# A change to a kernel

A Trainium2 kernel in raw Bass. Each change is traced through the code before it is run; then its result is given, and at the end why.

## The inputs

From the reference program:

~~~python
D_MODEL = 1024
BATCH = 1
SEQ = 1024
DEPTH = 2
N_MIXERS = 3
EPS = 1e-6
NEG_BIG = -1e30
POOL_WINDOWS = (2, 4, 8, 16)
POOL_WIDTH = 2 * D_MODEL
POOL_GROUP = POOL_WIDTH // len(POOL_WINDOWS)
ATT_GROUPS = ((128, 1), (512, 4), (2048, 16))
ATT_HEAD_DIM = 128
ATT_HEADS = D_MODEL // ATT_HEAD_DIM
ATT_WIDTH = ATT_HEADS * ATT_HEAD_DIM
ROPE_DIM = ATT_HEAD_DIM // 4
ROPE_THETA = 500000.0
RET_HEADS = 4
RET_QK_DIM = D_MODEL // RET_HEADS
RET_V_DIM = 2 * D_MODEL // RET_HEADS
RET_QK = RET_HEADS * RET_QK_DIM
RET_V = RET_HEADS * RET_V_DIM
RET_CHUNK = 128
RET_THETA = 10000.0
RET_DECAY_BASE = 5.0
N_POOL_LAYERS = len(range(0, DEPTH, N_MIXERS))
N_ATT_LAYERS = len(range(1, DEPTH, N_MIXERS))
N_RET_LAYERS = len(range(2, DEPTH, N_MIXERS))
kernel_name = "hybrid_pool_dilattn_retention_encoder"
F32 = jnp.float32
_drawn_inputs = setup_inputs
def setup_inputs(seed: int = 0) -> dict:
    key = jax.random.key(seed)
    ks = jax.random.split(key, 20)
    n_g = len(ATT_GROUPS)
    def dense(k, shape, fan_in):
        return jax.random.normal(k, shape, F32) * (fan_in ** -0.5)
    def gain(k, shape):
        return 1.0 + 0.02 * jax.random.normal(k, shape, F32)
    x = jax.random.normal(ks[0], (BATCH, SEQ, D_MODEL), F32)
    pool_norm = gain(ks[1], (N_POOL_LAYERS, D_MODEL))
    pool_w_in = dense(ks[2], (N_POOL_LAYERS, D_MODEL, 2 * POOL_WIDTH), D_MODEL)
    pool_w_group = dense(ks[3], (N_POOL_LAYERS, len(POOL_WINDOWS), POOL_GROUP, POOL_GROUP), POOL_GROUP)
    pool_scale = gain(ks[4], (N_POOL_LAYERS, POOL_WIDTH))
    pool_w_out = dense(ks[5], (N_POOL_LAYERS, POOL_WIDTH, D_MODEL), POOL_WIDTH)
    att_norm = gain(ks[6], (N_ATT_LAYERS, D_MODEL))
    att_w_in = dense(ks[7], (N_ATT_LAYERS, D_MODEL, 3 * n_g * ATT_WIDTH + ATT_WIDTH), D_MODEL)
    att_q_norm = gain(ks[8], (N_ATT_LAYERS, n_g, ATT_HEAD_DIM))
    att_k_norm = gain(ks[9], (N_ATT_LAYERS, n_g, ATT_HEAD_DIM))
    att_w_out = dense(ks[10], (N_ATT_LAYERS, ATT_WIDTH, D_MODEL), ATT_WIDTH)
    ret_norm = gain(ks[11], (N_RET_LAYERS, D_MODEL))
    ret_w_in = dense(ks[12], (N_RET_LAYERS, D_MODEL, 4 * RET_QK + 2 * RET_V), D_MODEL)
    ret_decay = (RET_DECAY_BASE + jnp.arange(RET_HEADS, dtype=F32))[None, None, :] \
        + 0.1 * jax.random.normal(ks[13], (N_RET_LAYERS, 2, RET_HEADS), F32)
    ret_w_out = dense(ks[14], (N_RET_LAYERS, RET_V, D_MODEL), RET_V)
    return {"x": x,
            "pool_norm": pool_norm, "pool_w_in": pool_w_in, "pool_w_group": pool_w_group,
            "pool_scale": pool_scale, "pool_w_out": pool_w_out,
            "att_norm": att_norm, "att_w_in": att_w_in, "att_q_norm": att_q_norm,
            "att_k_norm": att_k_norm, "att_w_out": att_w_out,
            "ret_norm": ret_norm, "ret_w_in": ret_w_in, "ret_decay": ret_decay, "ret_w_out": ret_w_out}
def setup_inputs(seed=0):
    import zlib
    import numpy as np
    out = dict(_drawn_inputs(seed))
    spreads = {}
    factors = {'pool_norm': 3.948,
     'pool_scale': 6.204,
     'att_norm': 8.0,
     'att_q_norm': 8.0,
     'att_k_norm': 8.0}
    for name, (base, spread) in spreads.items():
        noise = np.random.default_rng([zlib.crc32(name.encode()), seed]).standard_normal(out[name].shape)
        drawn = base * np.exp(spread * noise) if base else spread * noise
        out[name] = __import__('jax').numpy.asarray(drawn.astype(out[name].dtype))
    for name, factor in factors.items():
        out[name] = (out[name] * factor).astype(out[name].dtype)
    return out
~~~

## The kernel

This version passes the check below. Parts that the changes do not touch are left out, as marked.

~~~python
from contextlib import ExitStack
import concourse.bass as bass
from concourse import mybir
F32 = mybir.dt.float32
F32R = mybir.dt.float32r
I32 = mybir.dt.int32
ALU = mybir.AluOpType
ACT = mybir.ActivationFunctionType
AX_X = mybir.AxisListType.X
P = 128
EPS = 1e-6
ROPE = 32
SIDE = 64
STRIDE = (1, 4, 8)
WINDOWS = (2, 4, 8, 16)
PAD = 8
def encoder_program(nc, x, pool_norm, pool_w_in, pool_w_group, pool_scale, pool_w_out, att_norm, att_w_in,
                    att_q_norm, att_k_norm, att_w_out, ident_d, mask0_d, mask1_d, mask2_d, cos_d, sin_d,
                    edge_d, out):
    T, D = x.shape[1], x.shape[2]
    TB, KD = T // P, D // P
    PW = pool_w_out.shape[1]
    NG = len(WINDOWS)
    GB = PW // NG // P
    HD = P
    H = D // HD
    NA = len(STRIDE)
    HALF = 4
# ... lines 29 to 31 left out
    NCHUNK = (H // HALF) * NA
    Q, K, V = range(3)
    PARTS = (K, V, Q)
# ... lines 35 to 46 left out
    unit_of = {}
    def add(key, src, k, n):
        unit_of[key] = len(units)
# ... lines 50 to 71 left out
    UNITS0 = len(units)
# ... lines 73 to 83 left out
    NU = len(units)
    R0, R1, RAW = 4, 6, 2
    def slot(u):
        return u % R0 if u < UNITS0 else (u - UNITS0) % R1
    ctx = ExitStack()
    with ctx:
# ... lines 90 to 92 left out
        def sem(name):
            if name not in sems:
                sems[name] = ctx.enter_context(nc.semaphore(name))
            return sems[name]
        hTh = sb("hTh", [P, KD, TPAD], F32R)
        hTl = sb("hTl", [P, KD, TPAD], F32R)
        raw = sb("raw", [P, RAW, 1024], F32)
        ident = sb("ident", [P, P], F32)
        zero = sb("zero", [P, 1], F32)
# ... lines 102 to 107 left out
        with ExitStack() as l0:
            diff = sb("diff", [P, 2, GB, T], F32R, l0)
            diffh, diffl = diff[:, 0], diff[:, 1]
            w0 = sb("w0", [P, R0, 2, 1024], F32R, l0)
# ... lines 112 to 118 left out
        with ExitStack() as l1:
            w1 = sb("w1", [P, R1, 2, 1024], F32R, l1)
# ... lines 121 to 157 left out
        pair = [ctx.enter_context(nc.psum_tensor(f"pair{i}", [P, 1024], F32)) for i in range(4)]
        def bank(i):
            return pair[i // 2][:, 512 * (i % 2):512 * (i % 2) + 512]
        def wview(u, lo):
            src, k, n = units[u]
            t = w0 if u < UNITS0 else w1
# ... lines 164 to 170 stand in the diff
        xt_done, hhi_done, hlo_done, hpad_done = sem("xt_done"), sem("hhi_done"), sem("hlo_done"), sem("hpad_done")
        u_done, g_done, m_done, o_done = sem("u_done"), sem("g_done"), sem("m_done"), sem("o_done")
        u_copied, d_ready, dhi_done, diff_done = sem("u_copied"), sem("d_ready"), sem("dhi_done"), sem("diff_done")
        silu_done, z_ready, zhi_done, z_done, o_added = (sem("silu_done"), sem("z_ready"), sem("zhi_done"),
                                                         sem("z_done"), sem("o_added"))
        x1_out = sem("x1_out")
        acon_in, kpad_set, wcol_set = sem("acon_in"), sem("kpad_set"), sem("wcol_set")
        proj_done, qsq_done = sem("proj_done"), sem("qsq_done")
        qn_done, rope_done, qt_done, qkT_done, v_done = (sem("qn_done"), sem("rope_done"), sem("qt_done"),
                                                         sem("qkT_done"), sem("v_done"))
        s_done, masked, p_done, ptr_done, pt_ready, pv_done, u_evac = (
            sem("s_done"), sem("masked"), sem("p_done"), sem("ptr_done"), sem("pt_ready"), sem("pv_done"),
            sem("u_evac"))
        u_out = [sem("u_out0"), sem("u_out1")]
        stT_done, st_evac, st_out = sem("stT_done"), sem("st_evac"), sem("st_out")
        f_in, f_sub, f_exp, f_ready, f_out = sem("f_in"), sem("f_sub"), sem("f_exp"), sem("f_ready"), sem("f_out")
        uf_in, merged, o_out = [sem("uf_in0"), sem("uf_in1")], sem("merged"), sem("o_out")
        o_in = [sem(f"o_in{i}") for i in range(HALF)]
        yg_done, ysilu_done, y_ready, yhi_done, y_done = (sem("yg_done"), sem("ysilu_done"), sem("y_ready"),
                                                          sem("yhi_done"), sem("y_done"))
        z1_done, out_ready = sem("z1_done"), sem("out_ready")
        x1_in = [sem(f"x1_in{i}") for i in range(3)]
        out_sent = [sem(f"out_sent{i}") for i in range(3)]
        dve_step, table_loaded = sem("dve_step"), sem("table_loaded")
# ... lines 195 to 208 left out
        before = {}
# ... lines 210 to 223 left out
        def unit_released(u):
            key = key_of[u]
            kind, g = key[0], key[1]
            if kind == "U":
                return u_done, GB * g + key[2] + 1
            if kind == "G":
                return g_done, GB * g + key[2] + 1
            if kind == "M":
                return m_done, GB * g + 2 * key[2] + 2
            if kind == "O":
                return o_done, 2 * TB * g + TB * key[2] + TB
            if kind == "Y":
                return yg_done, g + 1
            n, i = (3 * g + PARTS.index(key[2]), key[3]) if kind == "A" else (3 * NCHUNK + g, key[2])
            if i < 3:
                return w_used, 3 * n + i + 1
            return (proj_done, TB * (n + 1)) if kind == "A" else (z1_done, TB * (g + 1))
# ... lines 241 to 258 left out
        def tile_at(t):
            return t // (3 * TB), PARTS[t // TB % 3], t % TB
        FIRST = (0, 1, 3, 4, 5, 6, 7)
        LEAD = 5
# ... lines 263 to 271 left out
        NT = NCHUNK * 3 * TB
        def attended(t):
            t -= 2
            if 0 <= t < NT and tile_at(t)[1] == Q:
                return TB * (t // (3 * TB)) + t % TB
            return None
        def slots(t):
            a, z = attended(t), attended(t - 1)
            for i in range(4):
                s = 4 * a + i if a is not None else None
                if s is not None:
                    first = 4 * TB * (a // TB)
                    yield s, s - 1 if s > first else None, s - 2 if s > first + 1 else None
                elif z is not None and i < 2:
                    yield None, 4 * z + 3 if i == 0 else None, 4 * z + 2 + i
                else:
# ... lines 288 to 294 stand in the diff
        merge_at = {v_steps[i]: m for m, i in enumerate((2, 5, TB, TB + 3, TB + 6, 2 * TB, 2 * TB + 3, 2 * TB + 6))}
# ... lines 296 to 302 left out
        def _(sp):
            def load_stats(half, groups):
                for g in groups:
                    sp.wait_ge(st_out, 16 * 2 * (NA * half + g + 1))
                    for s, t in enumerate((fm, fden)):
# ... lines 308 to 311 left out
                        for h in range(HALF):
                            src = st_d[g, s, HALF * half + h].rearrange("(r t j) -> t r j", r=STRIDE[g], t=TB)
                            dst = t[TB * h:TB * h + TB, g, :].rearrange("p (r j) -> p r j", r=STRIDE[g])
                            sp.dma_start(dst, src).then_inc(f_in, 16)
            def store_factors(half):
                sp.wait_ge(f_ready, half + 1)
# ... lines 318 to 320 left out
                sp.wait_ge(f_out, 16 * NA * (half + 1))
            def load_outputs(m):
                h, hf = m // 2, m % 2
                buf, arrived, _ = merge_buffer(m)
# ... lines 325 to 329 left out
                elif m == H:
                    for i in range(2):
                        sp.wait_ge(u_out[i], 16 * NCHUNK * TB // 2)
                elif m == H + 1:
                    sp.wait_ge(st_out, 16 * 2 * NCHUNK)
                else:
                    sp.wait_ge(merged, m - 1)
                for g in range(NA):
                    r = STRIDE[g]
                    src = u_d[g, h].rearrange("e (r f j) -> e r f j", r=r, f=2)[:, :, hf, :]
                    sp.dma_start(buf[:, g, :].rearrange("p (r j) -> p r j", r=r), src).then_inc(arrived, 16)
            def load_factors(m):
                h, hf = m // 2, m % 2
                buf, arrived, _ = merge_buffer(m)
                sp.dma_start(buf[:, NA:2 * NA, :],
                             f_d[:, h, 512 * hf:512 * hf + 512].unsqueeze(0).to_broadcast([P, NA, 512])).then_inc(arrived, 16)
# ... lines 346 to 348 left out
            def store_merged(m):
                h, hf = m // 2, m % 2
                sp.wait_ge(merged, m + 1)
                sp.dma_start(o_d[h, :, 512 * hf:512 * hf + 512], uf[:, 0, :]).then_inc(o_out, 16)
# ... lines 353 to 355 left out
            for u, (src, k, n) in enumerate(units):
# ... lines 357 to 363 stand in the diff
                    load_stats(0, range(NA))
                    store_factors(0)
                    load_merge(0)
                elif key == ("A", NA, Q, 1):
                    exchange(0)
                elif key == ("A", NA, Q, 3):
                    exchange(1)
                elif key == ("A", NA + 1, V, 3):
                    exchange(2)
                elif key == ("A", NA + 1, Q, 1):
                    exchange(3)
                elif key == ("A", NA + 1, Q, 3):
                    exchange(4)
                elif key == ("A", NA + 2, V, 3):
                    exchange(5)
                elif key == ("A", NA + 2, Q, 1):
                    exchange(6)
                elif key == ("A", NA + 2, Q, 3):
# ... lines 382 to 388 stand in the diff
                    store_factors(1)
                    load_factors(H)
# ... lines 391 to 427 stand in the diff
                nc.tensor.matmul(out, lh, rh, start=first, stop=False)
                nc.tensor.matmul(out, lh, rl, start=False, stop=False)
                return nc.tensor.matmul(out, ll, rh, start=False, stop=last)
            def transpose_x(layer, tb):
                n = layer * TB + tb
# ... lines 433 to 435 left out
                elif layer:
                    pe.wait_ge(*released(before["x"]))
                buf = (bufU, bufS)[tb % 2]
                for kd in range(KD):
                    last = nc.tensor.transpose(pair[3][:, kd * P:kd * P + P], buf[:, kd * P:kd * P + P], ident[:, :])
                last.then_inc(xt_done, 1)
            def features_by_tokens(u, pr, kdn, rh, rl, col=0):
                wh, wl = wview(u, False), wview(u, True)
                for kd in range(kdn):
                    for hf in range(2):
                        last = three(pair[pr][:, 512 * hf:512 * hf + 512], wh[:, kd, col:col + P],
                                     wl[:, kd, col:col + P], rh(kd, hf), rl(kd, hf), kd == 0, kd == kdn - 1)
                return last
# ... lines 449 to 453 left out
            for q in range(4):
                quarter = slice(256 * q, 256 * q + 256)
                for c in range(3):
# ... lines 457 to 463 stand in the diff
                                     hTl[:, kd, quarter], kd == 0, kd == KD - 1)
                    if q == 3:
                        last.then_inc(u_done, 1)
                    elif c < 2:
                        transpose_x(0, 2 * q + 2 + c)
            def output_part(g, po, tb, i):
                u, pr = unit_of[("O", g, po, i)], pair_of[("O", g, po, tb)]
                for hf in range(2):
                    features = slice(512 * hf, 512 * hf + 512)
                    last = three(pair[pr][:, features], zh[:, i, P * tb:P * tb + P], zl[:, i, P * tb:P * tb + P],
                                 wview(u, False)[:, 0, features], wview(u, True)[:, 0, features], i == 0, i == 1)
                return last
            X_AFTER = (3, 4, 5, 7)
            for n, job in enumerate(jobs):
# ... lines 478 to 481 left out
                kind, g = job[0], job[1]
# ... lines 483 to 495 stand in the diff
                else:
# ... lines 497 to 509 stand in the diff
                    output_part(g, po, tb, 1).then_inc(o_done, 1)
                    if (g, po) == (NG - 1, 1) and tb in X_AFTER:
                        transpose_x(1, X_AFTER.index(tb))
            def project(t, i):
                c, part, b = tile_at(t)
                u = unit_of[("A", c, part, i)]
                if i == 0 and t == TB:
                    pe.wait_ge(hpad_done, 2)
                if i == 0 and bank_before(t) >= 0:
                    cc, pp_, bb = tile_at(bank_before(t))
                    if pp_ == V:
                        pe.wait_ge(v_done, TB * cc + bb + 1)
# ... lines 522 to 528 stand in the diff
                                 wview(u, False)[:, k, :], wview(u, True)[:, k, :], kd == 0, kd == KD - 1)
                if i == 3:
                    last.then_inc(proj_done, 1)
                elif b == TB - 1:
                    last.then_inc(w_used, 1)
# ... lines 534 to 540 stand in the diff
                    last = three(bank(hf), wh[:, kd, :], wl[:, kd, :], tok(hTh)(kd, hf), tok(hTl)(kd, hf),
                                 kd == 0, kd == KD - 1)
                if (hf, i) == (1, 3):
                    last.then_inc(yg_done, 1)
            def transpose_qk(t):
                c, part, b = tile_at(t)
                n = qk_number(c, part, b)
# ... lines 548 to 550 left out
                if part == K and b == 1 and c:
                    pe.wait_ge(st_evac, c)
                for h in range(HALF):
                    last = nc.tensor.transpose(bank(2)[:, P * h:P * h + P], qn[:, n % 2, P * h:P * h + P], ident[:, :])
                last.then_inc(qt_done, 1)
            def scores(n):
                c, h, b = block_at(n)
                pe.wait_ge(qkT_done, qk_number(c, Q, b) + 1)
# ... lines 559 to 563 left out
            def transpose_p(n):
# ... lines 565 to 568 left out
                for i in range(key_cols(c % NA, b)[1] // P):
                    last = nc.tensor.transpose(bank(3 + n % 2)[:, P * i:P * i + P], pp[:, n % 2, P * i:P * i + P],
                                               ident[:, :])
                last.then_inc(ptr_done, 1)
            def values(n):
# ... lines 574 to 580 left out
                for i, v in enumerate(vb):
                    last = nc.tensor.matmul(bank(7)[:, P * h:P * h + P], vv[:, v, HD * h:HD * h + HD],
# ... lines 583 to 590 left out
            for t in range(TB // 2, NT + 3):
                for i, (s, tp, pv) in enumerate(slots(t)):
# ... lines 593 to 600 left out
                    if s is not None:
                        scores(s)
                    if tp is not None:
                        transpose_p(tp)
                    if pv is not None:
                        values(pv)
                if attended(t) is None and attended(t - 1) is not None:
                    pe.wait_ge(qkT_done, qk_number(*tile_at(min(t - 2, NT - 1))) + 1)
                    nc.tensor.transpose(bank(2)[0:2 * HALF * TB, 0:P],
                                        stat[:, :, :, :].rearrange("p s h b -> p (s h b)"),
                                        ident[:, :]).then_inc(stT_done, 1)
                if 1 <= t <= NT and tile_at(t - 1)[1] == Q:
# ... lines 613 to 619 stand in the diff
                    pe.wait_ge(u_evac, NCHUNK * TB)
                elif h > 3:
                    pe.wait_ge(ysilu_done, h - 3)
                last = features_by_tokens(u, h % 4, KD, tok(hTh), tok(hTl))
                last.then_inc(yg_done, 1)
            def project_out(n, hh):
                hf, tb = n // TB, n % TB
# ... lines 627 to 633 stand in the diff
                    last.then_inc(z1_done, 1)
                elif tb == TB - 1 and k:
                    last.then_inc(w_used, 1)
# ... lines 637 to 647 left out
        def _(dve):
            steps = [0]
            def link(ins):
                steps[0] += 1
                ins.then_inc(dve_step, 1)
                dve.wait_ge(dve_step, steps[0])
            def root_guess(v, y):
                link(nc.vector.tensor_scalar(y.bitcast(I32), v.bitcast(I32), -0.5, float(0x5F3759DF),
                                             ALU.mult, ALU.add))
            def newton(v, t, y, steps):
                for _ in range(steps):
# ... lines 659 to 664 stand in the diff
                    dve.wait_ge(o_done, n + 1)
                    nc.vector.tensor_tensor(xs[:, tb, :], pair[pair_of[("O", g, po, tb)]][:, :], xs[:, tb, :],
                                            ALU.add).then_inc(o_added, 1)
            def norm_x(layer):
                def lows(tb):
                    n = layer * TB + tb
                    dve.wait_ge(hhi_done, n + 1)
                    nc.vector.tensor_tensor(hTl[:, :, P * tb:P * tb + P],
                                            pair[3][:, :].rearrange("p (k c) -> p k c", k=KD),
                                            hTh[:, :, P * tb:P * tb + P].bitcast(F32), ALU.subtract).then_inc(hlo_done, 1)
                def roots(first, end):
                    dve.wait_ge(sq_done, layer * TB + end)
# ... lines 677 to 680 left out
                def scale(tb):
                    if tb >= 2:
                        dve.wait_ge(xt_done, layer * TB + tb - 1)
# ... lines 684 to 686 left out
                def add(*tbs):
# ... lines 688 to 690 left out
                dve.wait_ge(nw_in, 16 * (layer + 1))
# ... lines 692 to 721 left out
            def pool_block(g, c):
# ... lines 723 to 726 left out
                while k < w:
                    ext = w // 2 - k
                    lo, num = PAD - ext, T + 2 * ext
                    s = max(k // 2, 1)
                    a, b = (-1, 0) if k == 1 else (-s, s)
                    link(nc.vector.tensor_tensor(dst[:, lo:lo + num], src[:, lo + a:lo + a + num],
                                                 src[:, lo + b:lo + b + num], ALU.add))
                    src, dst, k = dst, src, 2 * k
                ends = src[:, PAD:PAD + T].rearrange("p (a b) -> p a b", b=8)[:, 0:TB * 16:TB * 16 - 1, :]
                link(nc.vector.tensor_tensor(ends, ends, edge[:, g, :, :], ALU.mult))
# ... lines 737 to 742 stand in the diff
                if w >= 8:
                    link(nc.vector.memset(bufU[:, 0:PAD], 0.0))
                    link(nc.vector.memset(bufU[:, PAD + T:], 0.0))
            def z_block(g, c):
                n = GB * g + c
                dve.wait_ge(silu_done, n + 1)
                dve.wait_ge(m_done, n + 1)
# ... lines 750 to 755 stand in the diff
            dve.wait_ge(xt_done, TB)
            link(nc.vector.memset(bufU[:, 0:PAD], 0.0))
            link(nc.vector.memset(bufU[:, PAD + T:], 0.0))
            for g in range(NG):
# ... lines 760 to 772 stand in the diff
            dve.wait_ge(xn_done, 2 * TB)
# ... lines 774 to 776 left out
            def fold(g, part):
                i = NA * (part == K) + g
                hr = ROPE // 2
                w = wrow[:, i, :].unsqueeze(1)
                nc.vector.tensor_tensor(cosw[:, :, :], cosb[:, g, :, :], w.to_broadcast([P, TB, ROPE]), ALU.mult)
                nc.vector.tensor_tensor(sinw[:, :, 0:hr], sinb[:, g, :, 0:hr],
                                        w[:, :, hr:].to_broadcast([P, TB, hr]), ALU.mult)
                link(nc.vector.tensor_tensor(sinw[:, :, hr:], sinb[:, g, :, hr:],
                                             w[:, :, 0:hr].to_broadcast([P, TB, hr]), ALU.mult))
# ... lines 786 to 834 left out
            def factors(half):
# ... lines 836 to 848 left out
                for g in range(NA):
                    last = nc.vector.tensor_tensor(natural(fden[:, g, :], g), grouped(fm, g), natural(ftot, g),
                                                   ALU.mult)
                last.then_inc(f_ready, 1)
            def merge(m):
# ... lines 854 to 865 left out
                link(nc.vector.tensor_tensor(buf[:, NA, :], buf[:, NA, :], buf[:, NA + 1, :], ALU.add))
                nc.vector.tensor_tensor(out, buf[:, NA, :], buf[:, NA + 2, :], ALU.add).then_inc(merged, 1)
            for t in range(NT + 3):
                c, part, b = tile_at(t - 1) if 1 <= t <= NT else (0, V, 1)
                stages = []
                if part != V:
                    if b == 0:
                        fold(c % NA, part)
                    stages = [mean_square, inverse_root, norm_and_rotate]
                for i, (s, tp, pv) in enumerate(slots(t)):
                    if s is not None:
                        row_max(s)
                    if tp is not None:
# ... lines 879 to 889 stand in the diff
                dve.wait_ge(u_out[i], 16 * NCHUNK * TB // 2)
            for h in range(H):
# ... lines 892 to 904 left out
                for hf in range(2):
                    tok_half = slice(512 * hf, 512 * hf + 512)
# ... lines 907 to 914 stand in the diff
        @block.scalar
        def _(act):
            act.dma_start(xs[:, 0, :], x2[0:P, :]).then_inc(xin[0], 16)
            act.dma_start(bufG[:, :], pool_norm[0:1, :].to_broadcast([P, D])).then_inc(nw_in, 16)
# ... lines 919 to 923 left out
            act.dma_start(edge[:, :, :, :].rearrange("p g a b -> p (g a b)"),
                          edge_d.to_broadcast([P, NG * 16])).then_inc(const_in, 16)
            def load_tables():
# ... lines 927 to 930 left out
                for k, w in enumerate((att_q_norm, att_k_norm)):
                    act.dma_start(wr[:, k], w[0:1, :, 0:ROPE].to_broadcast([P, NA, ROPE])).then_inc(acon_in, 16)
                    act.dma_start(wc[:, k], w[0, :, ROPE:HD].rearrange("g e -> e g"),
                                  allow_slow_non_contiguous=True).then_inc(acon_in, 16)
# ... lines 935 to 940 stand in the diff
                    act.wait_ge(xt_done, n + 1)
                    nc.scalar.activation(hTh[:, :, P * tb:P * tb + P],
                                         pair[3][:, :].rearrange("p (k c) -> p k c", k=KD),
                                         ACT.Copy).then_inc(hhi_done, 1)
                def square(tb):
                    n = layer * TB + tb
                    if layer == 0:
# ... lines 948 to 950 left out
                    else:
                        act.wait_ge(o_added, 2 * TB * NG - TB + tb + 1)
                        act.dma_start(x1_d[P * tb:P * tb + P, :], xs[:, tb, :]).then_inc(x1_out, 16)
                        if tb == 6:
                            act.wait_ge(o_added, 2 * TB * NG)
                            load_tables()
                    if n:
# ... lines 958 to 972 stand in the diff
                for tb in range(4, TB):
                    highs(tb)
                if layer == 1:
                    act.wait_ge(hhi_done, TB + 1)
                    nc.scalar.activation(hTh[:, :, T:TPAD], hTh[:, :, 0:SIDE].bitcast(F32),
                                         ACT.Copy).then_inc(hpad_done, 1)
            act.wait_ge(zero_set, 1)
            nc.scalar.activation(squares[:, 0:1], zero[:, :], ACT.Square).then_inc(table_loaded, 1)
            act.wait_ge(table_loaded, 1)
            norm_x(0)
            for g in range(NG):
                for c in range(GB):
                    n = GB * g + c
# ... lines 986 to 988 left out
                    else:
# ... lines 990 to 1000 stand in the diff
                    if n == 0:
                        act.wait_ge(xn_done, TB)
# ... lines 1003 to 1012 stand in the diff
            act.wait_ge(x1_out, 16 * TB)
# ... lines 1014 to 1016 left out
            def square(t):
                n = qk_number(*tile_at(t))
# ... lines 1019 to 1022 left out
            def take_qk(t):
                c, part, b = tile_at(t)
# ... lines 1025 to 1037 left out
            def take_v(t):
                c, part, b = tile_at(t)
# ... lines 1040 to 1049 left out
            def take_u(a):
# ... lines 1051 to 1054 left out
                nc.scalar.activation(uo[:, a % 2, :, :], bank(7).rearrange("p (h t) -> p h t", h=HALF),
                                     ACT.Copy).then_inc(u_evac, 1)
# ... lines 1057 to 1060 left out
            def take_stat(c):
# ... lines 1062 to 1064 left out
                nc.scalar.activation(statT[:, :], bank(2)[0:2 * HALF * TB, 0:P], ACT.Copy).then_inc(st_evac, 1)
# ... lines 1066 to 1073 left out
            for t in range(NT + 3):
                if 2 <= t <= NT + 1 and tile_at(t - 2)[1] == Q:
                    take_qk(t - 2)
                part = tile_at(t - 1)[1] if 1 <= t <= NT else None
                if part == V:
# ... lines 1079 to 1104 stand in the diff
            act.wait_ge(o_out, 16 * H)
            for h in range(HALF):
# ... lines 1107 to 1114 left out
            for h in range(H):
# ... lines 1116 to 1119 left out
                        load_x1(n)
                nc.scalar.activation(gate[:, h, :], pair[h % 4][:, :], ACT.Silu).then_inc(ysilu_done, 1)
# ... lines 1122 to 1133 stand in the diff
        "att_q_norm", "att_k_norm", "att_w_out"]
# ... lines 1135 to 1175 left out
~~~

## The check

Each version is built for the chip and then run in the instruction-level simulator with its race detector on. The run must end, and the outputs must be finite and agree with the reference within bounds. A version can fail by a data race, a semaphore race, a deadlock, NaN or inf, wrong values, a read of memory that it has not written, or a refusal by the build. The simulator fills memory that was never written with NaN and refuses most reads of bytes that still belong to an earlier tile. The race detector takes semaphore waits and drains, with what follows from them, as order. Queue order serves between TensorE's matmuls and transposes, except in the row-tile case below; on another engine it does not order a compute instruction's write after an earlier compute instruction's read, whatever the distance. It also counts as data races, when nothing orders them, two engines on one PSUM bank and 32-partition quadrant, reads included; two matmuls from different row tiles of one tiling mode into one bank and quadrant; and two Pool instructions in which different Q7 cores both read or both write the same 16 partitions, the cores being counted from each operand's start partition. A wait on an engine's compute instruction covers its earlier compute instructions. Most reads of SBUF or PSUM bytes last written under another tensor's name are refused, padding included.

## Change 1, to the kernel above

~~~diff
--- before.py
+++ after.py
@@ -164,7 +164,7 @@
             return t[:, slot(u), 1 if lo else 0, :].rearrange("p (k c) -> p k c", k=k)
         xin = [sem(f"xin{i}") for i in range(TB)]
         raw_in = [sem(f"raw_in{i}") for i in range(RAW)]
-        w_hi, w_hi_act, w_lo, w_used = sem("w_hi"), sem("w_hi_act"), sem("w_lo"), sem("w_used")
+        w_hi, w_lo, w_lo_pool, w_used = sem("w_hi"), sem("w_lo"), sem("w_lo_pool"), sem("w_used")
         const_in, ident_in, zero_set = sem("const_in"), sem("ident_in"), sem("zero_set")
         nw_in = sem("nw_in")
         sq_done, xn_done = sem("sq_done"), sem("xn_done")
@@ -288,7 +288,24 @@
                     yield None, None, None
         def block_at(n):
             return n // (HALF * TB), n % HALF, n // HALF % TB
-        act_units = [unit_of[("A", c, part, 3)] for c in range(NCHUNK) for part in PARTS if c or part == Q]
+        POOL_UNITS = [*range(4), *range(UNITS0, UNITS0 + 4)]
+        def lo_ready(u):
+            if u in POOL_UNITS:
+                return w_lo_pool, POOL_UNITS.index(u) + 1
+            return w_lo, u + 1 - sum(v < u for v in POOL_UNITS)
+        def hi_view(u):
+            return (w0 if u < UNITS0 else w1)[:, slot(u), 0, :]
+        def lo_view(u):
+            return (w0 if u < UNITS0 else w1)[:, slot(u), 1, :]
+        def after(key):
+            return unit_of[key] + R0
+        def next_part(t):
+            return (t // TB + 1) * 4 + UNITS0
+        def early_split(t):
+            steps = (3, 4) if t < TB else (3, 5)
+            return next_part(t) + steps.index(t % TB) if t < NT and t % TB in steps else None
+        def late_split(t):
+            return t == LEAD if t < TB else t < NT and t % TB == TB - 1
         block = ctx.enter_context(nc.Block())
         v_steps = [t + 1 for t in range(NT // 2, NT) if tile_at(t)[1] == V]
         factor_step = v_steps[0]
@@ -357,7 +374,7 @@
                 if u == 0:
                     sp.wait_ge(xin[0], 16)
                 if u >= RAW:
-                    sp.wait_ge(w_lo, u - RAW + 1)
+                    sp.wait_ge(*lo_ready(u - RAW))
                 sp.dma_start(raw[:, u % RAW, :].rearrange("p (k c) -> p k c", k=k), src).then_inc(raw_in[u % RAW], 16)
                 key = key_of[u]
                 if key == ("A", NA, V, 3):
@@ -382,7 +399,7 @@
                     store_merged(H - 1)
                     sp.wait_ge(o_out, 16 * H)
                     load_stats(1, (0, 1))
-                elif key == ("Y", 5):
+                elif key == ("Y", 7):
                     load_stats(1, (2,))
                     load_outputs(H)
                     load_outputs(H + 1)
@@ -391,37 +408,20 @@
                     load_factors(H + 1)
                     load_merge(H + 2)
                     load_merge(H + 3)
-                elif key == ("Y", 6):
+                elif key == ("Z", 0, 0):
                     load_merge(H + 4)
                     load_merge(H + 5)
-                elif key == ("Y", 7):
+                elif key == ("Z", 0, 1):
                     load_merge(H + 6)
                     load_merge(H + 7)
         @block.gpsimd
         def _(pool):
             nc.gpsimd.memset(zero[:, :], 0.0).then_inc(zero_set, 1)
             pool.wait_ge(zero_set, 1)
-            for u in range(NU):
-                pool.wait_ge(raw_in[u % RAW], 16 * (u // RAW + 1))
-                if u < UNITS0:
-                    if u >= R0:
-                        pool.wait_ge(*unit_released(u - R0))
-                elif u < UNITS0 + R1:
-                    if u < UNITS0 + 4:
-                        pool.wait_ge(m_done, GB * NG)
-                    else:
-                        pool.wait_ge(*unit_released(UNITS0 - 1))
-                else:
-                    pool.wait_ge(*unit_released(u - R1))
-                w = w0 if u < UNITS0 else w1
-                hi, lo = w[:, slot(u), 0, :], w[:, slot(u), 1, :]
-                r = raw[:, u % RAW, :]
-                if u in act_units:
-                    pool.wait_ge(w_hi_act, act_units.index(u) + 1)
-                else:
-                    nc.gpsimd.tensor_tensor(hi, r, zero[:, 0:1].to_broadcast([P, 1024]), ALU.add).then_inc(w_hi, 1)
-                    pool.wait_ge(w_hi, u + 1 - sum(a < u for a in act_units))
-                nc.gpsimd.tensor_tensor(lo, r, hi.bitcast(F32), ALU.subtract).then_inc(w_lo, 1)
+            for u in POOL_UNITS:
+                pool.wait_ge(w_hi, u + 1)
+                nc.gpsimd.tensor_tensor(lo_view(u), raw[:, u % RAW, :], hi_view(u).bitcast(F32),
+                                        ALU.subtract).then_inc(w_lo_pool, 1)
         @block.tensor
         def _(pe):
             def three(out, lh, ll, rh, rl, first, last):
@@ -457,7 +457,7 @@
                     if c == 0:
                         pe.wait_ge(hlo_done, 2 * q + 2)
                     if q == 0:
-                        pe.wait_ge(w_lo, c + 1)
+                        pe.wait_ge(*lo_ready(c))
                     wh, wl = wview(unit_of[("U", 0, c)], False), wview(unit_of[("U", 0, c)], True)
                     for kd in range(KD):
                         last = three(pair[c][:, quarter], wh[:, kd, :], wl[:, kd, :], hTh[:, kd, quarter],
@@ -483,13 +483,13 @@
                 pr = pair_of[job]
                 if kind in "UG":
                     u = unit_of[job]
-                    pe.wait_ge(w_lo, u + 1)
+                    pe.wait_ge(*lo_ready(u))
                     last = features_by_tokens(u, pr, KD, tok(hTh), tok(hTl))
                     last.then_inc(u_done if kind == "U" else g_done, 1)
                 elif kind == "M":
                     c = job[2]
                     u = unit_of[("M", g, c // 2)]
-                    pe.wait_ge(w_lo, u + 1)
+                    pe.wait_ge(*lo_ready(u))
                     pe.wait_ge(diff_done, GB * (g + 1))
                     last = features_by_tokens(u, pr, GB, tok(diffh), tok(diffl), P * (c % 2))
                     last.then_inc(m_done, 1)
@@ -497,13 +497,13 @@
                     po, tb = job[2], job[3]
                     lead = 3 if (g, po) == (NG - 1, 1) else 1
                     if tb == 0:
-                        pe.wait_ge(w_lo, unit_of[("O", g, po, 0)] + 1)
+                        pe.wait_ge(*lo_ready(unit_of[("O", g, po, 0)]))
                         pe.wait_ge(z_done, GB * g + 2 * po + 1)
                         for ahead in range(lead):
                             if ahead:
                                 pe.wait_ge(*released(before[("O", g, po, ahead)]))
                             output_part(g, po, ahead, 0)
-                        pe.wait_ge(w_lo, unit_of[("O", g, po, 1)] + 1)
+                        pe.wait_ge(*lo_ready(unit_of[("O", g, po, 1)]))
                         pe.wait_ge(z_done, GB * g + 2 * po + 2)
                     if tb >= lead:
                         output_part(g, po, tb, 0)
@@ -522,7 +522,7 @@
                     else:
                         pe.wait_ge(qn_done, qk_number(cc, pp_, bb) + 1)
                 if b == 0:
-                    pe.wait_ge(w_lo, u + 1)
+                    pe.wait_ge(*lo_ready(u))
                 for k in range(2):
                     kd = 2 * i + k
                     last = three(tile_bank(t), tokens(hTh, kd, c % NA, b, part), tokens(hTl, kd, c % NA, b, part),
@@ -534,7 +534,7 @@
             def first_gate(t, i):
                 hf, u = t - NT, unit_of[("Y", 0)]
                 if i == 0:
-                    pe.wait_ge(w_lo, u + 1)
+                    pe.wait_ge(*lo_ready(u))
                     pe.wait_ge(qn_done, qk_number(*tile_at(bank_before(t))) + 1)
                 wh, wl = wview(u, False), wview(u, True)
                 for kd in (2 * i, 2 * i + 1):
@@ -613,7 +613,7 @@
                     transpose_qk(t - 1)
             for h in range(1, H):
                 u = unit_of[("Y", h)]
-                pe.wait_ge(w_lo, u + 1)
+                pe.wait_ge(*lo_ready(u))
                 if h == 1:
                     pe.wait_ge(st_evac, NCHUNK)
                 elif h == 3:
@@ -627,7 +627,7 @@
                 i, k = hh // 2, hh % 2
                 u = unit_of[("Z", hf, i)]
                 if tb == 0 and k == 0:
-                    pe.wait_ge(w_lo, u + 1)
+                    pe.wait_ge(*lo_ready(u))
                 last = three(bank(n % 4), yh[:, hh, P * tb:P * tb + P], yl[:, hh, P * tb:P * tb + P],
                              wview(u, False)[:, k, :], wview(u, True)[:, k, :], hh == 0, hh == H - 1)
                 if hh == H - 1:
@@ -659,6 +659,10 @@
                     link(nc.vector.scalar_tensor_tensor(out=t, in0=y, scalar=-0.5, in1=y, op0=ALU.mult, op1=ALU.mult))
                     link(nc.vector.tensor_tensor(t, t, v, ALU.mult))
                     link(nc.vector.scalar_tensor_tensor(out=y, in0=t, scalar=1.5, in1=y, op0=ALU.add, op1=ALU.mult))
+            def split_lo(u):
+                dve.wait_ge(w_hi, u + 1)
+                nc.vector.tensor_tensor(lo_view(u), raw[:, u % RAW, :], hi_view(u).bitcast(F32),
+                                        ALU.subtract).then_inc(w_lo, 1)
             def add_out(g, po, tbs=range(TB)):
                 for tb in tbs:
                     n = 2 * TB * g + TB * po + tb
@@ -737,6 +741,7 @@
                 mid = src[:, PAD:PAD + T]
                 nc.vector.scalar_tensor_tensor(out=mid, in0=mid, scalar=1.0 / w, in1=pair[pair_of[("U", g, c)]][:, :],
                                                op0=ALU.mult, op1=ALU.subtract).then_inc(d_ready, 1)
+                split_lo(after(("U", g, c)))
                 dve.wait_ge(dhi_done, n + 1)
                 nc.vector.tensor_tensor(diffl[:, c, :], mid, diffh[:, c, :].bitcast(F32),
                                         ALU.subtract).then_inc(diff_done, 1)
@@ -750,6 +755,8 @@
                 nc.vector.scalar_tensor_tensor(out=bufG[:, :], in0=pair[pair_of[("M", g, c)]][:, :],
                                                scalar=pscale[:, n:n + 1], in1=bufG[:, :], op0=ALU.mult,
                                                op1=ALU.mult).then_inc(z_ready, 1)
+                if c == 0:
+                    split_lo(after(("G", g, 0)))
                 dve.wait_ge(zhi_done, n + 1)
                 nc.vector.tensor_tensor(zl[:, c % 2, :], bufG[:, :], zh[:, c % 2, :].bitcast(F32),
                                         ALU.subtract).then_inc(z_done, 1)
@@ -760,13 +767,24 @@
                 pool_block(g, 0)
                 if g:
                     add_out(g - 1, 1)
+                    split_lo(after(("O", g - 1, 1, 0)))
+                    split_lo(after(("O", g - 1, 1, 1)))
                 for c in range(1, GB):
                     pool_block(g, c)
                 z_block(g, 0)
                 z_block(g, 1)
-                add_out(g, 0)
+                split_lo(after(("M", g, 0)))
+                split_lo(after(("G", g, 1)))
+                add_out(g, 0, range(1))
+                split_lo(after(("G", g, 2)))
+                add_out(g, 0, range(1, TB))
+                split_lo(after(("O", g, 0, 0)))
+                split_lo(after(("O", g, 0, 1)))
                 z_block(g, 2)
                 z_block(g, 3)
+                if g < NG - 1:
+                    split_lo(after(("M", g, 1)))
+                    split_lo(after(("G", g, 3)))
             norm_x(1)
             dve.wait_ge(x1_out, 16 * TB)
             dve.wait_ge(acon_in, 16 * 9)
@@ -879,11 +897,19 @@
                         take_pt(tp)
                     if i < len(stages):
                         stages[i](t - 1)
+                    if late_split(t) and i in (2, 3):
+                        split_lo(next_part(t) + i)
+                if early_split(t) is not None:
+                    split_lo(early_split(t))
+                if t in (NT, NT + 1):
+                    split_lo(unit_of[("Y", 4 + t - NT)])
                 if t == factor_step:
                     factors(0)
                 if t in merge_at:
                     merge(merge_at[t])
             factors(1)
+            split_lo(unit_of[("Y", 6)])
+            split_lo(unit_of[("Y", 7)])
             dve.wait_ge(pv_done, NCHUNK * TB * HALF)
             dve.wait_ge(st_out, 16 * 2 * NCHUNK)
             for i in range(2):
@@ -907,8 +933,13 @@
                     dve.wait_ge(yhi_done, 2 * h + hf + 1)
                     nc.vector.tensor_tensor(yl[:, h, tok_half], yo[:, hf, :], yh[:, h, tok_half].bitcast(F32),
                                             ALU.subtract).then_inc(y_done, 1)
+                if h < 6:
+                    split_lo(unit_of[("Z", h // 4, h % 4)])
             for n in range(2 * TB):
                 dve.wait_ge(x1_in[n % 3], 16 * (n // 3 + 1))
+                if n == TB - 1:
+                    split_lo(unit_of[("Z", 1, 2)])
+                    split_lo(unit_of[("Z", 1, 3)])
                 dve.wait_ge(z1_done, n + 1)
                 s = n % 3
                 nc.vector.tensor_tensor(uf[:, s, :], bank(n % 4), uf[:, s, :], ALU.add).then_inc(out_ready, 1)
@@ -935,6 +966,13 @@
                 act.dma_start(mask0[:, :, :], mask0_d.rearrange("m p c -> p m c")).then_inc(acon_in, 16)
                 act.dma_start(mask1[:, :, :], mask1_d.rearrange("m p c -> p m c")).then_inc(acon_in, 16)
                 act.dma_start(mask2[:, :], mask2_d).then_inc(acon_in, 16)
+            def split_hi(u):
+                act.wait_ge(raw_in[u % RAW], 16 * (u // RAW + 1))
+                if UNITS0 <= u < UNITS0 + R1:
+                    act.wait_ge(m_done, GB * NG)
+                elif u >= R0:
+                    act.wait_ge(*unit_released(u - (R0 if u < UNITS0 else R1)))
+                nc.scalar.activation(hi_view(u), raw[:, u % RAW, :], ACT.Copy).then_inc(w_hi, 1)
             def norm_x(layer):
                 def highs(tb):
                     n = layer * TB + tb
@@ -958,15 +996,20 @@
                         act.wait_ge(sq_done, n)
                     nc.scalar.activation(squares[:, :], xs[:, tb, :], ACT.Square,
                                          accum_out=ss[:, tb:tb + 1]).then_inc(sq_done, 1)
+                u = UNITS0 if layer else 0
                 square(0)
                 square(1)
+                split_hi(u)
                 highs(0)
+                split_hi(u + 1)
                 square(2)
                 square(3)
                 highs(1)
+                split_hi(u + 2)
                 square(4)
                 square(5)
                 highs(2)
+                split_hi(u + 3)
                 highs(3)
                 square(6)
                 square(7)
@@ -990,11 +1033,15 @@
                         act.wait_ge(diff_done, n)
                     nc.scalar.activation(bufU[:, PAD:PAD + T], pair[pair_of[("U", g, c)]][:, :],
                                          ACT.Copy).then_inc(u_copied, 1)
+                    split_hi(after(("U", g, c)))
                     act.wait_ge(d_ready, n + 1)
                     if g:
                         act.wait_ge(m_done, GB * g)
                     fin = bufU if g % 2 else bufS
                     nc.scalar.activation(diffh[:, c, :], fin[:, PAD:PAD + T], ACT.Copy).then_inc(dhi_done, 1)
+                    if g and c == 0:
+                        split_hi(after(("O", g - 1, 1, 0)))
+                        split_hi(after(("O", g - 1, 1, 1)))
                 for c in range(GB):
                     n = GB * g + c
                     act.wait_ge(g_done, n + 1)
@@ -1003,10 +1050,22 @@
                     else:
                         act.wait_ge(z_done, n)
                     nc.scalar.activation(bufG[:, :], pair[pair_of[("G", g, c)]][:, :], ACT.Silu).then_inc(silu_done, 1)
+                    if c == 0:
+                        split_hi(after(("G", g, 0)))
+                    elif c == 2:
+                        split_hi(after(("G", g, 2)))
+                        split_hi(after(("O", g, 0, 0)))
+                        split_hi(after(("O", g, 0, 1)))
                     act.wait_ge(z_ready, n + 1)
                     if n >= 2:
                         act.wait_ge(o_done, 2 * TB * ((n - 2) // GB) + TB * ((n - 2) % GB // 2) + TB)
                     nc.scalar.activation(zh[:, c % 2, :], bufG[:, :], ACT.Copy).then_inc(zhi_done, 1)
+                    if c == 1:
+                        split_hi(after(("M", g, 0)))
+                        split_hi(after(("G", g, 1)))
+                    elif c == 3 and g < NG - 1:
+                        split_hi(after(("M", g, 1)))
+                        split_hi(after(("G", g, 3)))
             act.wait_ge(z_done, GB * NG)
             act.dma_start(bufG[:, :], att_norm[0:1, :].to_broadcast([P, D])).then_inc(nw_in, 16)
             norm_x(1)
@@ -1079,26 +1138,34 @@
                     take_v(t - 1)
                 elif part is not None:
                     square(t - 1)
+                last = late_split(t)
+                if last and part != Q:
+                    split_hi(next_part(t) + 2)
+                if t == LEAD:
+                    split_hi(next_part(t) + 3)
                 if 2 <= t <= NT + 1 and tile_at(t - 2)[1] == K:
                     take_qk(t - 2)
+                if last and part != Q and t > LEAD:
+                    split_hi(next_part(t) + 3)
                 z = attended(t - 1)
                 for i, (s, tp, pv) in enumerate(slots(t)):
                     if i == 2 and z is not None:
                         take_u(z)
                     if s is not None:
                         exps(s)
+                    if last and part == Q and i in (0, 1):
+                        split_hi(next_part(t) + 2 + i)
                 if attended(t) is None and z is not None:
                     take_stat(z // TB)
                 if t == factor_step:
                     exp_factors(0)
-                if t + 1 < NT and (t + 1) % TB == 0:
-                    c, part, _ = tile_at(t + 1)
-                    u = unit_of[("A", c, part, 3)]
-                    if u in act_units:
-                        act.wait_ge(raw_in[u % RAW], 16 * (u // RAW + 1))
-                        act.wait_ge(*unit_released(u - R1))
-                        nc.scalar.activation(w1[:, slot(u), 0, :], raw[:, u % RAW, :], ACT.Copy).then_inc(w_hi_act, 1)
+                if early_split(t) is not None:
+                    split_hi(early_split(t))
+                if t in (NT, NT + 1):
+                    split_hi(unit_of[("Y", 4 + t - NT)])
             exp_factors(1)
+            split_hi(unit_of[("Y", 6)])
+            split_hi(unit_of[("Y", 7)])
             act.wait_ge(u_out[0], 16 * NCHUNK * TB // 2)
             act.wait_ge(u_out[1], 16 * NCHUNK * TB // 2)
             act.wait_ge(st_out, 16 * 2 * NCHUNK)
@@ -1122,12 +1189,17 @@
                 for hf in range(2):
                     act.wait_ge(y_ready, 2 * h + hf + 1)
                     nc.scalar.activation(yh[:, h, 512 * hf:512 * hf + 512], yo[:, hf, :], ACT.Copy).then_inc(yhi_done, 1)
+                if h < 6:
+                    split_hi(unit_of[("Z", h // 4, h % 4)])
             for n in range(2 * TB + 1):
                 if 2 <= n < 2 * TB:
                     load_x1(n)
                 if n >= 1:
                     act.wait_ge(out_ready, n)
                     act.dma_start(tile(out2, n - 1), uf[:, (n - 1) % 3, :]).then_inc(out_sent[(n - 1) % 3], 16)
+                if n == TB - 1:
+                    split_hi(unit_of[("Z", 1, 2)])
+                    split_hi(unit_of[("Z", 1, 3)])
             for i in range(3):
                 act.wait_ge(out_sent[i], 16 * len(range(i, 2 * TB, 3)))
 _INS = ["x", "pool_norm", "pool_w_in", "pool_w_group", "pool_scale", "pool_w_out", "att_norm", "att_w_in",
~~~

### Trace

1. Hunks in order.
 - `w_hi_act` goes; `w_lo_pool` comes.
 - `act_units` gives way to `POOL_UNITS` (0..3 and UNITS0..UNITS0+3), `lo_ready`, `after`, `early_split` and `late_split`.
 - SP: the raw wait is `lo_ready(u - RAW)`. Merge traffic moves from Y5/Y6/Y7 to Y7/Z00/Z01.
 - Pool: only eight subtractions remain.
 - PE: `w_lo` waits become `lo_ready`.
 - DVE: `split_lo` writes `w0`/`w1` low halves, in pool, attention, gate and output phases.
 - ACT: `split_hi` writes all high halves, in the same phases and in `norm_x`.

2. Operands. `split_hi` is an ACT Copy from `raw` to SBUF, F32R out. `split_lo` is a DVE subtraction of two SBUF tensors into SBUF. No PSUM is touched, and no tensor grows.

3. Do the counts name the right units? `w_hi` counts u+1, so ACT must go in unit order. Layer 0 has 14 units per group, 56 in all. The ACT sequence is U(g,0), O(g-1,1,0), O(g-1,1,1), U1, U2, U3, G0, M0, G1, G2, O00, O01, M1, G3. DVE has the same sequence: `pool_block(g, 0)`, the two O's after `add_out(g - 1, 1)`, U1..U3, G0 inside `z_block(g, 0)`, then M0, G1, G2, O00, O01, M1, G3. For g=3, M1, G3, O10, O11 are skipped, leaving 52 calls for units 4..55. The unit list itself is left out, but both engines agree and the count fits. `lo_ready(4)` is w_lo 1, `lo_ready(55)` is 52, `lo_ready(60)` is 53.

4. Each semaphore has one producer: `w_hi` ACT, `w_lo` DVE, `w_lo_pool` Pool. Could two increments meet one wait? One in-order producer each closes it.

5. Memory order. `split_hi(u)` waits for raw and for release of the slot by PE. PE released it only after `lo_ready`, so the old low-half writer and its read of the high half are behind. `split_lo` waits `w_hi`, which carries both facts. SP overwrites raw after the low half of u-2, which followed the high half. Closed for SBUF, including slot 0 passing from Pool (unit 0) to DVE (unit 4).

6. Removed wait: units UNITS0+4 and +5 used to wait `unit_released(UNITS0 - 1)`; now `UNITS0 <= u < UNITS0 + R1` waits only `m_done` 16. `w1` slots 4 and 5 may overlay `w0`, still read by the last O jobs. Their calls are `early_split(3)` = 60 and `early_split(4)` = 61. Before that ACT passed `act.wait_ge(o_added, 2 * TB * NG)` in `square(6)` of `norm_x(1)`, and each addition follows its `o_done`. The order survives by another path. Slots 0..3 are covered by `m_done`, the same condition as before.

7. Deadlock, pool phase, g middle. At c=2 ACT splits after G2, O00, O01 before waiting `z_ready`. The O pair waits for all eight O(g,0) tiles, whose banks DVE frees in `add_out(g, 0, range(1))` and `add_out(g, 0, range(1, TB))`. The raw for the O01 step needs `split_lo(after(("G", g, 2)))`, which DVE reaches after one addition and which needs only the first of ACT's three splits. DVE then drains the other tiles. No cycle. At g≥1, c=0, ACT waits for O(g-1,1) after `dhi_done`, so DVE has left `pool_block(g, 0)` and runs the additions.

8. Attention. Part p loads 60+4p.. during its steps. For t=75: unit 96; t=77: 97; t=79: 98 and 99. Slot release of the late pair needs `w_used` from tile 7 of the part, i=0 and 1, issued by PE in the same step. For K, ACT's first split stands before `take_qk(t - 2)`; PE's projection at i=0 needs no transpose of that step. For Q, ACT splits after `exps` at i=0,1 and DVE at i=2,3. For V, `take_v(t - 1)` precedes both. These hold if tile t is projected at step t.

9. First part: the late pair is at t=5 and needs `w_used` 1 and 2, thus tile 7 projected. The PE prologue that uses `FIRST` and the two schedule lines are left out. Seven banks in `FIRST` hold seven tiles and tile 7 waits for one evacuation, which suits an early first part; the printed lines do not decide it.

10. SP detours. Unit 99 is followed by `store_factors(0)`, which waits for DVE step 81; raw 100 is first needed at t=83. Unit 101's exchange waits for the merge ending step 83; raw 102 is needed at 87. Unit 103: merge at 86, raw 104 at 91. Unit 111: merge at 105, raw 112 at 107. Unit 113: merge at 108, raw 114 at 111. Unit 123: 129 against 131. Unit 125: 132 against 135. Unit 127: 135 against 139. All clear.

11. Gates. Units 132 and 133 go at t=144, 145. SP then loads raw 134 and 135, and only at Y7 asks for the last statistics; `factors(1)` needs those, and precedes `split_lo` of 134. Raw 135 needs low 133, done. At the old place, Y5, nothing in this order would differ for statistics, but merge waits would have stood before Y6. Y6 needs `yg_done` 1 and Y7 needs 2, neither depending on DVE's next work.

12. Z units. Raw 136 follows `load_merge(H + 3)`, which waits merged 10; raw 137 follows merged 12; raw 138 follows merged 14. DVE wants them at the ends of h=0, 1, 2. That demands two second-half merges per head from h=0. The DVE lines that place them are left out; eight merges over four heads with exactly this spacing fit. Releases: 136..141 need `yg_done` 3..8, and gate h needs `ysilu_done` h-3, at most 5-1, always reached one head earlier.

13. Last pair, 142 and 143, at n=7. They need `w_used` 55 and 56: 18·3=54 from attention, then Z00 and Z01 at tile 7. ACT has issued `load_x1(7)` and waited `out_ready` 7, which DVE gave at n=6. DVE waits `w_hi` at n=7 before `z1_done` 8; PE's tile 7 does not need units 142 or 143. No cycle.

14. Weighing: values are the same split arithmetic. No race or count fault appears. The riskiest access is the write to `w1` slots 4 and 5, closed by `act.wait_ge(o_added, 2 * TB * NG)`. The remaining risk is deadlock at t=5 or at raw 136, where deciding lines are left out. The forecast is a pass.

Verdict before the run: it passes the check (chance of passing: 77 in 100).

### Result

The version passed the check. It also gave the right result on a Trainium2 chip.

## Why change 1 passed

A near version deadlocked:

~~~text
DeadlockException: Deadlock detected!
simulate(): machine quiescent with 43 timeline(s) still parked — deadlock:
  core 0 I-10332: parked on SemWait { wait: SyncWait { sync_type: semaphore, id: 179, ant_name: Some("out_ready"), wait_mode: sem_ge_imm, wait_value: Some(1), wait_reg: None }, receive_overhead_ns: 29 }
  core 0 I-1034
~~~

From that version to this one:

~~~diff
--- before.py
+++ after.py
@@ -936,8 +936,9 @@
                 if h < 6:
                     split_lo(unit_of[("Z", h // 4, h % 4)])
-            split_lo(unit_of[("Z", 1, 2)])
-            split_lo(unit_of[("Z", 1, 3)])
             for n in range(2 * TB):
                 dve.wait_ge(x1_in[n % 3], 16 * (n // 3 + 1))
+                if n == TB - 1:
+                    split_lo(unit_of[("Z", 1, 2)])
+                    split_lo(unit_of[("Z", 1, 3)])
                 dve.wait_ge(z1_done, n + 1)
                 s = n % 3
@@ -1191,6 +1192,4 @@
                 if h < 6:
                     split_hi(unit_of[("Z", h // 4, h % 4)])
-            split_hi(unit_of[("Z", 1, 2)])
-            split_hi(unit_of[("Z", 1, 3)])
             for n in range(2 * TB + 1):
                 if 2 <= n < 2 * TB:
@@ -1199,4 +1198,7 @@
                     act.wait_ge(out_ready, n)
                     act.dma_start(tile(out2, n - 1), uf[:, (n - 1) % 3, :]).then_inc(out_sent[(n - 1) % 3], 16)
+                if n == TB - 1:
+                    split_hi(unit_of[("Z", 1, 2)])
+                    split_hi(unit_of[("Z", 1, 3)])
             for i in range(3):
                 act.wait_ge(out_sent[i], 16 * len(range(i, 2 * TB, 3)))
~~~

The tightest place is the last pair, `Z(1,2)` and `Z(1,3)`, units 142 and 143. They take the slots of units 136 and 137, so `split_hi` waits for `w_used` 55 and 56. PE gives those only in `project_out` at `tb == TB - 1`, output tile 7.

Tile n writes `bank(n % 4)`, so tile 4 needs the bank that DVE empties with the first `out_ready`.

The near version placed both splits before the output loops. ACT waited for `w_used` 55. DVE waited in `split_lo` for `w_hi` 143, ahead of its first `out_ready`. PE could not pass tile 3. The message shows a wait parked on `out_ready` 1, likely PE's before tile 4, since that line is left out.

In the passing version, `if n == TB - 1:` puts the splits at n = 7. DVE has issued additions 0 to 6 by then, and tile 7 needs only bank 3, freed by `out_ready` 4. ACT has issued `load_x1(7)` and passed `out_ready` 7. PE needs units 142 and 143 only for the second half, from tile 8. The rule comes from the code: a wait must not stand ahead of the work that its own signal depends on. The simulator run passed, and so did the chip run.

The trace in hindsight. Step 13 decided it: `w_used` 55 and 56 come at tile 7, and nothing in that tile waits for units 142 or 143.

False words:
- Step 1, "only eight subtractions remain": the `memset` of `zero` and its wait remain too.
- Step 7, "so DVE has left `pool_block(g, 0)`": `dhi_done` only lets DVE go on to the `diffl` subtraction there.
- Step 12, "always reached one head earlier": the split ending head h needs gate h+2, which waits for `ysilu_done` h-1, given at head h-2, two heads earlier.

Steps 3 (unit order), 9 (tile 7's bank at t=5), 10 (`exchange`) and 12 (merge placement) rested on left-out lines or a guess. The pass settles the deadlock doubts at t=5 and raw 136.

To carry over. When slot-refill work moves onto the engines that also empty the PSUM banks, find for each refill which tile releases its slot, and check that the bank evacuations which that tile depends on stand earlier in the same engine's program.
